# A change to a kernel

A Trainium2 kernel in raw Bass. Each change is traced through the code before it is run; then its result is given, and at the end why.

## The inputs

From the reference program:

~~~python
D_MODEL = 1024
BATCH = 1
SEQ = 512
DEPTH = 1
PLE_DIM = 256
D_MIX = D_MODEL
W_GRP = D_MIX // 4
N_HEADS_GRP = 4
HEAD_DIM = W_GRP // N_HEADS_GRP
GMLP_CHUNK = 128
RGLRU_CONV = 4
RGLRU_C = 8.0
HGRN_CHUNK = 64
POOL_WINDOWS = (2, 4, 8, 16)
D_FF = 2816
FFN_CONV = 3
EPS = 1e-6
COLS_A = 2 * W_GRP
COLS_B = 2 * W_GRP
COLS_C = 4 * W_GRP
COLS_D = W_GRP
OFF_B = COLS_A
OFF_C = OFF_B + COLS_B
OFF_D = OFF_C + COLS_C
D_PROJ = OFF_D + COLS_D
DEPTH_2 = 2
HEAD_DIM_2 = 64
ATTN_Q_HEADS = 8
ATTN_KV_HEADS = 2
ATTN_GROUP = ATTN_Q_HEADS // ATTN_KV_HEADS
ATTN_WIDTH = ATTN_Q_HEADS * HEAD_DIM_2
ATTN_KV_WIDTH = ATTN_KV_HEADS * HEAD_DIM_2
WINDOW = 128
ATTN_BLOCK = 128
RWKV_HEADS = 8
RWKV_WIDTH = RWKV_HEADS * HEAD_DIM_2
DECAY_LORA = 64
ICLR_LORA = 64
GATE_LORA = 128
RWKV_SIZES = (RWKV_WIDTH, RWKV_WIDTH, RWKV_WIDTH, DECAY_LORA, ICLR_LORA, GATE_LORA)
RWKV_COLS = sum(RWKV_SIZES)
RWKV_LN_EPS = 64e-5
RET_HEADS = 8
RET_WIDTH = RET_HEADS * HEAD_DIM_2
RET_CHUNK = 128
def setup_inputs(seed=0):
    out = dict(first_inputs(seed))
    for name, value in second_inputs(seed + 1).items():
        if name != "x":
            out[name + "_2"] = value
    return out
def setup_inputs(seed=0):
    import zlib
    import numpy as np
    out = dict(_drawn_inputs(seed))
    spreads = {}
    factors = {'a_ln_g': 8.0,
     'a_ln_b': 7.787,
     'b_ba': 8.0,
     'b_bx': 8.0,
     'c_norm_g': 5.286,
     'norm2_g': 2.71,
     'norm3_g': 26.327,
     'attn_q_norm_g_2': 8.0,
     'attn_k_norm_g_2': 8.0,
     'attn_sinks_2': 147.906,
     'rwkv_w2_2': 8.0,
     'rwkv_a0_2': 3.614,
     'rwkv_k_k_2': 7.183,
     'rwkv_k_a_2': 5.912,
     'rwkv_lnx_g_2': 6.065,
     'rwkv_lnx_b_2': 5.984,
     'norm2_g_2': 2.706}
    for name, (base, spread) in spreads.items():
        noise = np.random.default_rng([zlib.crc32(name.encode()), seed]).standard_normal(out[name].shape)
        drawn = base * np.exp(spread * noise) if base else spread * noise
        out[name] = jnp.asarray(drawn.astype(out[name].dtype))
    for name, factor in factors.items():
        out[name] = (out[name] * factor).astype(out[name].dtype)
    return out
~~~

## The kernel

This version passes the check below. Parts that the changes do not touch are left out, as marked.

~~~python
from contextlib import ExitStack
import numpy as np
import concourse.bass as bass
from concourse import mybir
F32, F32R, U32 = mybir.dt.float32, mybir.dt.float32r, mybir.dt.uint32
ACT, ALU = mybir.ActivationFunctionType, mybir.AluOpType
AX = mybir.AxisListType
P = 128
T = 512
NT = T // P
D = 1024
DC = D // P
LAYERS = 2
HD = 64
CH = 64
FFC = 2816 // P
PARTS = (8, 8, 6)
EPS = 1e-6
LN_EPS = 64e-5
# ... lines 20 to 23 left out
RW_PAIRS, RET_PAIRS, AT_PAIRS = 7, 8, 3
LAYER_PAIRS = RW_PAIRS + RET_PAIRS + AT_PAIRS + O_PAIRS + X_OUT + FFN_PAIRS
G_N1, G_N2, G_N3, G_FIN, G_L = 0, 1, 2, 3, 4
V_MU, V_W0, V_A0, V_KK, V_KA, V_RK, V_LNG, V_LNB, V_GQ, V_GK, V_SINK = 0, 14, 18, 22, 26, 30, 34, 38, 42, 43, 44
# ... lines 28 to 30 left out
def shape_constants():
# ... lines 32 to 37 left out
    c["eps"] = np.tile(np.array([EPS, LN_EPS]), (P, 1))
# ... lines 39 to 78 left out
def build(nc, dram, out):
    ctx = ExitStack()
    with ctx:
        at = [16512]
        def place(name, shape, dt=F32, offset=None):
            n = 4 * int(np.prod(shape))
            if offset is None:
                offset = at[0]
                at[0] += (n + 31) // 32 * 32
            return nc.alloc_sbuf_tensor_at(name, [P, *shape], dt, offset=offset), offset
        x, _ = place("x", (DC, T))
        xg_hi, _ = place("xg_hi", (DC, T), F32R)
        xg_lo, _ = place("xg_lo", (DC, T), F32R)
        junk, _ = place("junk", (1,))
        raw, _ = place("raw", (2, DC * P))
        w_hi, _ = place("w_hi", (2, DC * P), F32R)
        w_lo, _ = place("w_lo", (2, DC * P), F32R)
        rstd, _ = place("rstd", (T,))
        sumsq, _ = place("sumsq", (T,))
        K = {}
        for name, shape in KEEP:
            K[name], _ = place(name, shape)
        base = at[0]
        for name, shape in FIRST:
            K[name], _ = place(name, shape, U32 if name == "hgmask" else F32)
        z, _ = place("z", (18, T))
        y_hi, _ = place("y_hi", (DC, T), F32R)
        y_lo, _ = place("y_lo", (DC, T), F32R)
        m1 = {}
        for name, shape in (("ta", (2, T)), ("tb", (2, T)), ("tc", (2, T)), ("td", (2, T + 16)), ("te", (2, T)), ("tf", (2, T)),
                            ("tg", (2, T)), ("th", (2, T))):
            m1[name], _ = place("m1_" + name, shape)
        att, _ = place("att", (2, 2, 4, P))
        sml, _ = place("sml", (64,))
        S1, _ = place("S1", (2, P))
        assert at[0] <= 229376, at[0]
        at[0] = base
        for name, shape in RWKV:
            K[name], _ = place(name, shape)
        end = at[0]
        at[0] = base
        for name, shape in RETAT:
            K[name], _ = place(name, shape)
        at[0] = max(end, at[0])
# ... lines 123 to 126 left out
        y1_hi, _ = place("y1_hi", (4, T), F32R, offset=rw_at)
        y1_lo, _ = place("y1_lo", (4, T), F32R, offset=rw_at + C4)
        z_at, _ = place("z_at", (6, T), offset=rw_at + 2 * C4)
        y2_hi, _ = place("y2_hi", (4, T), F32R, offset=rt_at)
        y2_lo, _ = place("y2_lo", (4, T), F32R, offset=rt_at + C4)
        hid_hi, _ = place("hid_hi", (DC, T), F32R, offset=rt_at)
        hid_lo, _ = place("hid_lo", (DC, T), F32R, offset=rt_at + 2 * C4)
        emb_at = base + 24 * 1024
        emb_hi, _ = place("emb_hi", (2, T), F32R, offset=emb_at)
        emb_lo, _ = place("emb_lo", (2, T), F32R, offset=emb_at + C4 // 2)
        emb, _ = place("emb", (2, T), F32, offset=emb_at + C4)
        assert emb_at + 3 * C4 // 2 <= rt_at and base + 4 * sum(int(np.prod(shape)) for _, shape in FIRST) <= emb_at
        rw = {}
        for name, shape in (("AR", (4, 2, P)), ("bon", (4, P)), ("sq", (4, P)), ("tokB", (T,)),
                            ("tokK", (T,)), ("tokV", (T,)), ("tokA", (T,)), ("W", (T,)), ("U", (T,)), ("S", (4, P)),
                            ("pc", (4, 2))):
            rw[name], _ = place("rw_" + name, shape)
        lo_at, hi_at = at[0], at[0] + 2 * C4
# ... lines 145 to 147 left out
        for k, name in enumerate(("G", "X", "Y", "TL")):
# ... lines 149 to 151 left out
        assert hi_at + 2 * C4 <= 229376, hi_at
        at[0] = scratch
        mixed, _ = place("mixed", (DC, T))
        ffn = {}
        for name in ("sq", "t", "act", "h"):
            ffn[name], _ = place("ffn_" + name, (T,))
        mixer = at[0]
        for name, shape in (("pad", (2, T + 2)), ("cv", (2, T))):
            ffn[name], _ = place("ffn_" + name, shape)
        rstd_fin, sumsq_fin = ffn["cv"][:, 0, :], ffn["cv"][:, 1, :]
        at[0] = mixer
        rt = {}
        for name, shape in (("t1", (4, P)), ("t2", (4, P)), ("qr", (4, P)), ("kr", (4, P)), ("qx", (4, P)),
# ... lines 165 to 178 stand in the diff
            return ctx.enter_context(nc.semaphore(name))
        raw_in = [sem(f"raw_in{s}") for s in range(2)]
        w_split = [sem(f"w_split{s}") for s in range(2)]
        hi_done = [sem(f"hi_done{s}") for s in range(2)]
        slot_done = [sem(f"slot_done{s}") for s in range(2)]
# ... lines 184 to 190 left out
        pool_turn, act_turn, pe_turn, dve_turn = sem("pool_turn"), sem("act_turn"), sem("pe_turn"), sem("dve_turn")
        s1 = {n: sem("b1_" + n) for n in (
            "z", "vT", "iev", "act1", "vn", "wm", "sv", "conv", "ri", "sig", "la", "ea", "mlt", "scan", "hx", "hl", "lf", "lv",
            "ex", "qk", "sc", "scev", "kh", "khT", "khv", "o", "kv", "st", "on", "os", "osq", "pool", "dwy", "sqr",
            "gel", "sil")}
        s2 = {n: sem("rw_" + n) for n in (
            "z", "lora_in", "lora", "pre", "sig", "kkr", "nrm_in", "nrm", "rn", "root", "L", "exp", "opk", "ops", "tr", "tok",
            "sc", "scev", "g1", "x", "xev", "tl", "y", "yi", "xg", "xgev", "w", "wev", "ah", "ahev", "u", "uev", "sread", "st", "stev", "yo",
            "ysb", "ysum", "yc", "ysq", "yvar", "yroot", "done")}
# ... lines 200 to 206 stand in the diff
            return ap.unsqueeze(2).to_broadcast([ap.shape[0], ap.shape[1], n])
        def mid(ap, n):
            return ap.unsqueeze(1).to_broadcast([ap.shape[0], n, ap.shape[1]])
        def r3(ap, k):
            return ap.rearrange("p (a b) -> p a b", a=k)
        def bits(ap):
            return ap.bitcast(F32)
        def tile_of(t, a, k, n):
            return t[:, a:a + k, bass.ts(n, P)]
        block = ctx.enter_context(nc.Block())
        @block.sync
        def _(sp):
            def load(pairs, names, I0, index=None, from_pair=0):
                def one(i):
                    for s in range(2):
                        src = dram[names[s]] if index is None else dram[names[s]][index]
                        n = src.shape[-1]
                        sp.wait_ge(w_split[s], I0 + i + 1)
                        sp.sem_inc(pe_turn, 1)
                        sp.dma_start(raw[:, s, 0:n], src[i + from_pair, s] if len(src.shape) == 4 else src[i + from_pair]).then_inc(raw_in[s], 16)
                with sp.Fori(0, pairs) as i:
# ... lines 228 to 243 left out
            with sp.Fori(0, LAYERS) as l:
                I = B1_PAIRS + l * LAYER_PAIRS
                sp.dma_start(K["vec2"][:], dram["vec2"][l]).then_inc(layer_in, 16)
                for name, _ in RWKV:
                    sp.dma_start(K[name][:], dram[name][l] if len(dram[name].shape) > 1 + len(dict(RWKV)[name]) else dram[name]).then_inc(layer_in, 16)
                for n, name in ((RW_PAIRS, "w2_rw"), (RET_PAIRS, "w2_ret"), (AT_PAIRS, "w2_at")):
                    load(n, (name, name), I, l); I = I + n
                sp.wait_ge(s2["done"], l * NT + NT)
                sp.sem_inc(pe_turn, 1)
# ... lines 253 to 264 left out
        def _(pool):
            for s in range(2):
                pool.sem_inc(w_split[s], 1)
            def split(pairs, widths, I0):
                with pool.Fori(0, pairs) as i:
                    for s in range(2):
# ... lines 271 to 278 left out
                        nc.gpsimd.tensor_tensor(w_lo[:, s, 0:n], raw[:, s, 0:n], bits(w_hi[:, s, 0:n]),
                                                ALU.subtract).then_inc(w_split[s], 1)
# ... lines 281 to 295 left out
        def _(pe):
# ... lines 297 to 301 left out
            def slot(s, I, a, chunks):
                hi, lo = a
                pe.wait_ge(w_split[s], I + 2)
                pe.wait_ge(acc_free[s], I + 1)
                pe.sem_inc(pe_turn, 1)
                n = len(chunks)
                for m, v in ((0, hi), (0, lo), (1, hi)):
                    w = (w_hi, w_lo)[m]
                    for k, c in enumerate(chunks):
                        last = mm(acc[s][:], w[:, s, k * P:(k + 1) * P], v[:, c, :], v is hi and m == 0 and k == 0, m == 1 and k == n - 1)
                    if v is lo:
                        last.then_inc(hi_done[s], 1)
                last.then_inc(slot_done[s], 1)
            def late(s, I, a, chunks, ready, count, order=None):
                pe.wait_ge(w_split[s], I + 2)
                pe.wait_ge(acc_free[s], I + 1)
                pe.sem_inc(pe_turn, 1)
                n = len(chunks)
                for i, k in enumerate(order or range(n)):
                    w, c = slice(k * P, (k + 1) * P), chunks[k]
                    pe.wait_ge(ready, count + i + 1)
                    pe.sem_inc(pe_turn, 1)
# ... lines 324 to 337 left out
            def slots(pairs, I0, a, chunks):
                with pe.Fori(0, pairs) as i:
                    for s in range(2):
                        slot(s, I0 + i, a, chunks)
            xg, hid, yy, em = (xg_hi, xg_lo), (hid_hi, hid_lo), (y_hi, y_lo), (emb_hi, emb_lo)
            y1, y2, four = (y1_hi, y1_lo), (y2_hi, y2_lo), range(4)
            full = range(DC)
            def stats(count):
                pe.wait_ge(sumsq_ready, count)
                pe.sem_inc(pe_turn, 1)
# ... lines 348 to 357 left out
            def head_sums(o, v):
                return mm(o, K["headones"][:], v, True, True)
# ... lines 360 to 366 left out
            def transposed(b, src):
# ... lines 368 to 371 left out
                last.then_inc(s1["vT"], 1)
# ... lines 373 to 401 left out
            count = 0
            for lev in range(8):
                pe.wait_ge(s1["qk"], lev + 1)
                for half in range(2):
                    if count >= 2:
                        pe.wait_ge(s1["scev"], count - 1)
# ... lines 408 to 417 left out
                    last.then_inc(s1["sc"], 1)
# ... lines 419 to 430 left out
            for n in range(NT):
# ... lines 432 to 447 left out
                last.then_inc(s1["kv"], 1)
# ... lines 449 to 463 left out
            with pe.Fori(0, LAYERS) as l:
# ... lines 465 to 467 left out
                pe.sem_inc(pe_turn, 1)
                pe.wait_ge(layer_in, load_wait * (1 + len(RWKV)) * (l + 1))
                pe.sem_inc(pe_turn, 1)
                with pe.Fori(0, NT) as n:
                    it, F = l * NT + n, I + 2 * n
                    def after(name, k, per=1):
                        pe.wait_ge(s2[name], it * per + k)
                        pe.sem_inc(pe_turn, 1)
# ... lines 476 to 484 left out
                    head_sums(bank[1][:], rw["bon"][:].rearrange("p a b -> p (a b)")).then_inc(s2["nrm"], 1)
# ... lines 486 to 492 left out
                            nc.tensor.transpose(bank[b][:, j * P:(j + 1) * P], rw[src][:, j, :], K["ident"][:])
# ... lines 494 to 496 left out
                    for h in range(8):
# ... lines 498 to 504 left out
                        mm(b[:, 2 * P:4 * P], rw["KT"][r, j, :], ar, True, True).then_inc(s2["sc"], 1)
# ... lines 506 to 512 left out
                    for lev in range(1, 6):
# ... lines 514 to 522 left out
                        for half in range(2):
# ... lines 524 to 529 left out
                            last.then_inc(s2["xg"], 1)
# ... lines 531 to 539 left out
                    for c in range(2):
# ... lines 541 to 559 left out
                        for j in range(4):
                            js = slice(j * P, (j + 1) * P)
# ... lines 562 to 565 left out
                        j, p = h // 2, h % 2
                        o = bank[0][p * HD:(p + 1) * HD, j * P:(j + 1) * P]
                        last = mm(o, rw["U"][:, h * HD:(h + 1) * HD], rw["SC"][:, h, 1, :], False, h == 7, True)
                    last.then_inc(s2["yo"], 1)
                    after("ysb", 1)
                    head_sums(r3(bank[2][:], 4), tile_of(z_rw, 4, 4, n)).then_inc(s2["ysum"], 1)
# ... lines 572 to 578 stand in the diff
                pe.sem_inc(pe_turn, 1)
                with pe.Fori(0, NT) as n:
                    it, F = l * NT + n, I + 2 * n
                    def after(name, k, per=1):
                        pe.wait_ge(s3[name], it * per + k)
                        pe.sem_inc(pe_turn, 1)
                    pe.wait_ge(s3["z"], l + 1)
                    after("rev", 1, 2)
                    mm(bank[0][:], K["swap"][:], tile_of(z_rt, 0, 4, n), True, True)
                    mm(bank[1][:], K["swap"][:], tile_of(z_rt, 4, 4, n), True, True).then_inc(s3["sw"], 1)
                    after("vf", 1)
                    for j in range(4):
                        last = nc.tensor.transpose(bank[5][:, j * P:(j + 1) * P], rt["o"][:, j, :], K["ident"][:])
                    last.then_inc(s3["vT"], 1)
                    slot(0, F, xg, full)
                    after("rot", 1)
                    for p in range(2):
                        r = slice(p * HD, (p + 1) * HD)
                        for j in range(4):
                            mm(bank[2 + p][:, j * P:(j + 1) * P], rt["kr"][r, j, :], rt["qr"][r, j, :], True, True)
                    for j in range(4):
                        last = nc.tensor.transpose(bank[4][:, j * P:(j + 1) * P], rt["kr"][:, j, :], K["ident"][:])
                    last.then_inc(s3["sc"], 1)
                    slot(1, F, y1, four)
                    after("kz", 1)
                    after("vt", 1)
                    for j in range(4):
                        js = slice(j * P, (j + 1) * P)
# ... lines 607 to 611 left out
                    for j in range(4):
                        js = slice(j * P, (j + 1) * P)
                        last = mm(bank[1][:, js], rt["kz"][:, js], rt["vt"][:, js], True, True)
                    last.then_inc(s3["o"], 1)
                    after("osb", 1)
                    head_sums(bank[5][:], rt["sq"][:].rearrange("p a b -> p (a b)")).then_inc(s3["osum"], 1)
                    slot(0, F + 1, xg, full)
                    slot(1, F + 1, y1, four)
                I = I + 2 * NT
                pe.wait_ge(s3["done"], l * NT + NT)
                pe.sem_inc(pe_turn, 1)
                with pe.Fori(0, NT) as n:
                    it, F = l * NT + n, I + 2 * n
# ... lines 625 to 652 stand in the diff
                        j, p = h // 2, h % 2
# ... lines 654 to 660 stand in the diff
                pe.sem_inc(pe_turn, 1)
                with pe.Fori(0, DC) as j:
                    slot(0, I + j, xg, full)
                    slot(1, I + j, y1, four)
                I = I + DC
                hid0 = FFC + l * (DC + FFC)
# ... lines 667 to 669 left out
        def _(dve):
# ... lines 671 to 673 left out
            def tt(o, a, b, op=ALU.mult):
                return v.tensor_tensor(o, a, b, op)
            def done(s, I):
                dve.wait_ge(slot_done[s], I + 2)
            def splitted(hi, lo, src):
                v.tensor_copy(hi, src)
                dve.drain()
                return tt(lo, src, bits(hi), ALU.subtract)
            def norm_chunk(j, gain):
                v.tensor_scalar(ffn["t"][:], x[:, j, :], gain, None, ALU.mult)
                tt(ffn["sq"][:], x[:, j, :], x[:, j, :])
# ... lines 685 to 688 left out
                tt(xg_lo[:, j, :], ffn["t"][:], bits(xg_hi[:, j, :]), ALU.subtract).then_inc(xg_ready, 1)
# ... lines 690 to 696 left out
            def add_to_x(I0, gain=None, final=False):
# ... lines 698 to 700 left out
                with dve.Fori(0, X_OUT) as i:
                    for s in range(2):
                        j = 2 * i + s
                        done(s, I0 + i)
                        tt(x[:, j, :], x[:, j, :], acc[s][:], ALU.add).then_inc(acc_free[s], 1)
# ... lines 706 to 717 left out
            def swiglu(I, pre0, gain):
                for k, n in enumerate(PARTS):
                    with dve.Fori(0, n) as i:
# ... lines 721 to 723 left out
                        scaled(1, I + i, ffn["sq"][:]).then_inc(acc_free[1], 1)
# ... lines 725 to 732 left out
            def ms(ap, val=0.0):
                return v.memset(ap, val)
# ... lines 735 to 887 left out
            def chosen(lev):
                for half in range(2):
                    dve.wait_ge(s1["sc"], 2 * lev + half + 1)
# ... lines 891 to 895 left out
            for lev in range(7):
# ... lines 897 to 903 left out
                if lev == 1:
                    dve.wait_ge(s1["vT"], 2)
                decayed(lev)
                dve.sem_inc(s1["qk"], 1)
                if lev > 0:
                    chosen(lev - 1)
            dve.sem_inc(s1["qk"], 1)
# ... lines 911 to 958 left out
            for n in range(NT):
                dve.wait_ge(s1["kv"], n + 1)
# ... lines 961 to 1069 left out
            vec2 = K["vec2"]
            def pcol(k, n=4):
                return vec2[:, k:k + n]
            with dve.Fori(0, LAYERS) as l:
# ... lines 1074 to 1097 left out
                def after(name, it, k, per=1):
                    dve.wait_ge(s2[name], it * per + k)
                def say(name, k=1):
                    dve.drain()
                    dve.sem_inc(s2[name], k)
# ... lines 1103 to 1118 left out
                def rwkv_tile(n, before):
                    it, F = l * NT + n, I + 2 * n
                    def take(s, k):
                        scaled(s, F + k, z_rt[:, bass.ds(4 * n + 2 * k + s, 1), :].rearrange("p a b -> p (a b)")).then_inc(acc_free[s], 1)
# ... lines 1123 to 1152 left out
                    v.tensor_scalar(rw["sq"][:], r3(bank[0][:], 4), 1e-24, None, ALU.max)
# ... lines 1154 to 1188 left out
                    for lev in range(1, 6):
# ... lines 1190 to 1193 left out
                        for half in range(2):
                            after("y", it, 2 * (lev - 1) + half + 1, 10)
                            tt(rw["Y"][:, 4 * half:4 * half + 4], r3(bank[3 + half][:], 4), mid(K["ident"][:], 4), ALU.add)
                            say("yi")
                    if before is not None:
                        gated(before)
                    for c in range(2):
                        after("sread", it, c + 1, 2)
                        tt(rw["S"][:], rw["S"][:], bc(rw["pc"][:, :, c], P))
                        dve.drain()
                        after("st", it, c + 1, 2)
                        for p in range(2):
                            r = slice(p * HD, (p + 1) * HD)
                            tt(rw["S"][r, :, r], rw["S"][r, :, r], r3(bank[1][r, :], 4)[:, :, r], ALU.add)
                        say("stev")
                    after("yo", it, 1)
                    dve.sem_inc(dve_turn, 1)
                    v.tensor_copy(zk, r3(bank[0][:], 4))
                    say("ysb")
                    after("ysum", it, 1)
                    v.scalar_tensor_tensor(zk, r3(bank[2][:], 4), -1.0 / HD, zk, ALU.mult, ALU.add)
                    dve.drain()
                    tt(r3(rw["U"][:], 4), zk, zk)
                    say("ysq")
                rwkv_tile(0, None)
                with dve.Fori(1, NT) as n:
                    rwkv_tile(n, n - 1)
                normalised(NT - 1)
# ... lines 1222 to 1230 stand in the diff
                    dve.drain()
                    dve.sem_inc(o_gate, 1)
                def branch(i, first, dst):
                    dve.wait_ge(o_sig, l * O_PAIRS + i + 1)
                    done(1, first + i)
                    tt(dst, acc[1][:], ffn["act"][:]).then_inc(acc_free[1], 1)
                    dve.drain()
                O = I
                dve.wait_ge(retat_in, load_wait * len(RETAT) * (l + 1))
                ms(rt["R"][:])
                dve.drain()
                dve.sem_inc(s3["z"], 1)
                with dve.Fori(0, NT) as n:
                    it = l * NT + n
                    def after(name, k, per=1):
                        dve.wait_ge(s3[name], it * per + k)
                    def say(name, k=1):
                        dve.drain()
                        dve.sem_inc(s3[name], k)
                    say("rev")
                    cosn, sinn = (mid(K[k][:, bass.ts(n, P)], 4) for k in ("cos", "sin"))
                    for a, dst in ((0, "qr"), (4, "kr")):
                        tt(rt["t1"][:], tile_of(z_rt, a, 4, n), cosn)
# ... lines 1254 to 1261 left out
                    gate(2 * n, O)
                    after("sc", 1)
                    for p in range(2):
                        tt(rt["ST"][:, p], r3(bank[2 + p][:], 4), K["dmat"][:, p])
                    tt(r3(rt["kz"][:], 8), r3(bank[4][:], 8), bc(K["zeta"][:], HD))
                    say("kz")
                    branch(2 * n, O, mixed[:, 2 * n, :])
                    after("o", 1)
                    v.tensor_copy(rt["o"][:], r3(bank[0][:], 4))
                    dve.drain()
                    tt(rt["sq"][:], rt["o"][:], rt["o"][:])
                    say("osb")
                    tt(rt["R"][:], rt["R"][:], bc(K["cdecay"][:], P))
                    dve.drain()
                    for p in range(2):
                        r = slice(p * HD, (p + 1) * HD)
                        tt(rt["R"][r, :, r], rt["R"][r, :, r], r3(bank[1][r, :], 4)[:, :, r], ALU.add)
                    say("rev")
                    after("root", 1)
                    tt(rt["o"][:], rt["o"][:], rt["sq"][:])
                    dve.drain()
                    after("silu", 1)
                    tt(rt["o"][:], rt["o"][:], rt["gs"][:])
                    dve.drain()
                    splitted(tile_of(y2_hi, 0, 4, n), tile_of(y2_lo, 0, 4, n), rt["o"][:])
# ... lines 1287 to 1296 stand in the diff
                        dve.wait_ge(s4[name], it * per + k)
                    def add_branch(k):
                        j = 2 * n + k
                        branch(DC + j, O, ffn["sq"][:])
                        tt(mixed[:, j, :], mixed[:, j, :], ffn["sq"][:], ALU.add)
                        dve.drain()
# ... lines 1303 to 1348 stand in the diff
                    v.tensor_copy(an["o"][:], r3(bank[4][:], 4))
                    dve.drain()
                    splitted(tile_of(y1_hi, 0, 4, n), tile_of(y1_lo, 0, 4, n), an["o"][:])
                    say("done")
                with dve.Fori(0, DC) as j:
                    gate(2 * DC + j, O)
                    branch(2 * DC + j, O, ffn["h"][:])
                    tt(ffn["h"][:], ffn["h"][:], mixed[:, j, :], ALU.add)
# ... lines 1357 to 1363 left out
                ms(rstd_fin, 1.0)
# ... lines 1365 to 1367 left out
        def _(act):
            def fn(o, i, f, **kw):
                return nc.scalar.activation(o, i, f, **kw)
            def rsqrt(o, sums, n, eps=None):
                if eps is None:
                    fn(o, sums, ACT.Ln)
                else:
                    fn(o, sums, ACT.Ln, scale=1.0 / n, bias=K["eps"][:, eps:eps + 1])
                act.drain()
                return fn(o, o, ACT.Exp, scale=-0.5)
            def log_table():
                fn(junk[:], K["eps"][:, 0:1], ACT.Ln)
            def roots(count):
                act.wait_ge(stat_ready, count)
                act.sem_inc(act_turn, 1)
                rsqrt(rstd[:], bank[5][:], D, 0).then_inc(root_ready, 1)
            def gates(n, pre0, f, src="t"):
                with act.Fori(0, n) as i:
                    act.wait_ge(h_pre, pre0 + i + 1)
                    act.sem_inc(act_turn, 1)
# ... lines 1388 to 1397 left out
            fn(lp[2], lp[1], ACT.Exp).then_inc(s1["ea"], 1)
# ... lines 1399 to 1406 left out
            act.wait_ge(s1["vT"], 1)
# ... lines 1408 to 1419 left out
            fn(inv, inv, ACT.Exp, scale=-1.0).then_inc(s1["scan"], 1)
            act.wait_ge(s1["lv"], 1)
            ag = sml[:, 48:56].rearrange("p (n c) -> p n c", n=NT)
            rsqrt(sml[:, 0:4], ag[:, :, 1], 1, 0).then_inc(s1["sqr"], 1)
            act.wait_ge(s1["hx"], 1)
            fn(m1["tb"][:], m1["tb"][:], ACT.Sqrt, scale=2.0).then_inc(s1["hl"], 1)
# ... lines 1426 to 1429 left out
            fn(m1["tf"][:], m1["tf"][:], ACT.Ln, bias=1.0).then_inc(s1["sil"], 1)
            act.wait_ge(s1["z"], 6)
            fn(z[:, 6:8, :], z[:, 6:8, :], ACT.Silu)
            act.wait_ge(s1["vT"], 2)
# ... lines 1434 to 1438 left out
            for lev in range(7):
                act.wait_ge(s1["ex"], lev + 1)
                e = m1[("ta", "tf")[lev % 2]]
                fn(e[:], e[:], ACT.Exp).then_inc(s1["hl"], 1)
            act.wait_ge(s1["ex"], 8)
            fn(m1["tf"][:], m1["td"][:, :, 0:T], ACT.Exp)
            fn(m1["ta"][:], m1["ta"][:], ACT.Exp).then_inc(s1["hl"], 1)
# ... lines 1446 to 1454 left out
            with act.Fori(0, LAYERS) as l:
                roots(2 * l + 5)
                act.wait_ge(s2["z"], l + 1)
                act.sem_inc(act_turn, 1)
                fn(z_rw[0:HD, 12, :], z_rw[0:HD, 12, :], ACT.Tanh)
                fn(z_rw[:, 13, :], z_rw[:, 13, :], ACT.Sigmoid).then_inc(s2["lora_in"], 1)
                with act.Fori(0, NT) as n:
                    it = l * NT + n
                    def after(name, k, per=1):
                        act.wait_ge(s2[name], it * per + k)
                        act.sem_inc(act_turn, 1)
# ... lines 1466 to 1472 left out
                    fn(rw["Dl"][:], rw["Dl"][:], ACT.Exp, scale=-DECAY).then_inc(s2["exp"], 1)
                    log_table()
                    after("rn", 1)
                    rsqrt(rw["sq"][:], rw["sq"][:], 1).then_inc(s2["root"], 1)
                    after("tr", 1)
                    fn(rw["tokB"][:], bank[0][:], ACT.Copy)
                    fn(rw["tokK"][:], bank[1][:], ACT.Copy)
                    fn(rw["tokV"][:], bank[2][:], ACT.Copy)
                    fn(rw["tokA"][:], bank[5][:], ACT.Copy).then_inc(s2["tok"], 1)
                    for half in range(2):
                        after("x", half + 1, 2)
                        fn(rw["X"][:, 4 * half:4 * half + 4], r3(bank[half][:], 4), ACT.Copy).then_inc(s2["xev"], 1)
                    for lev in range(1, 6):
                        for half in range(2):
                            after("xg", 2 * (lev - 1) + half + 1, 10)
                            if lev < 5:
                                fn(rw["X"][:, 4 * half:4 * half + 4], r3(bank[half][:], 4), ACT.Copy)
                            fn(rw["G"][:, 4 * half:4 * half + 4], r3(bank[(2, 5)[half]][:], 4), ACT.Copy).then_inc(s2["xgev"], 1)
                    after("w", 1)
                    fn(rw["W"][:], bank[3][:], ACT.Copy).then_inc(s2["wev"], 1)
                    after("ah", 1)
                    fn(rw["bon"][:], r3(bank[5][:], 4), ACT.Copy).then_inc(s2["ahev"], 1)
                    for c in range(2):
                        cs = slice(c * CH, (c + 1) * CH)
                        after("u", c + 1, 2)
                        fn(rw["U"][cs, :], bank[(4, 3)[c]][cs, :], ACT.Copy).then_inc(s2["uev"], 1)
                    log_table()
                    after("yvar", 1)
                    rsqrt(rw["U"][:], bank[5][:], HD, 1).then_inc(s2["yroot"], 1)
                def gate_sigmoid(i):
# ... lines 1503 to 1508 stand in the diff
                    it = l * NT + n
                    def after(name, k, per=1):
                        act.wait_ge(s3[name], it * per + k)
                        act.sem_inc(act_turn, 1)
                    after("rev", 1, 2)
                    fn(rt["o"][:], tile_of(z_rt, 12, 4, n), ACT.Copy).then_inc(s3["vf"], 1)
                    fn(rt["gs"][:], tile_of(z_rt, 8, 4, n), ACT.Silu).then_inc(s3["silu"], 1)
                    after("vT", 1)
                    fn(rt["vt"][:], bank[5][:], ACT.Copy).then_inc(s3["vt"], 1)
                    gate_sigmoid(2 * n)
# ... lines 1519 to 1549 stand in the diff
                roots(2 * l + 6)
                gates(FFC, FFC + PE_PAIRS + l * FFC, ACT.Silu)
def slots(w, order=None):
    k, n = w.shape[0] // P, w.shape[1] // P
    s = w.reshape(k, P, n, P).transpose(2, 1, 0, 3)
    if order is not None:
        s = s[np.asarray(order)]
    return np.ascontiguousarray(s).reshape(-1, 2, P, k * P)
# ... lines 1558 to 1561 left out
def block_diagonal(w):
    o = np.zeros((P, 2, P), w.dtype)
    for h in range(4):
        p = slice((h % 2) * HD, (h % 2 + 1) * HD)
        o[p, h // 2, p] = w[h]
    return o
def lay_out(a):
# ... lines 1569 to 1580 left out
    def ffn(name, up, down):
        pairs, at = slots(up, both), 0
# ... lines 1583 to 1602 left out
    for l in range(LAYERS):
# ... lines 1604 to 1614 left out
        gate, up = slots(w["w_ffn_gate"]).reshape(FFC, P, DC * P), slots(w["w_ffn_up"]).reshape(FFC, P, DC * P)
        pairs, at = np.stack([gate, up], 1), 0
# ... lines 1617 to 1643 left out
~~~

## The check

Each version is built for the chip and then run in the instruction-level simulator with its race detector on. The run must end, and the outputs must be finite and agree with the reference within bounds. A version can fail by a data race, a semaphore race, a deadlock, NaN or inf, wrong values, a read of memory that it has not written, or a refusal by the build. The simulator fills memory that was never written with NaN and refuses most reads of bytes that still belong to an earlier tile. The race detector takes semaphore waits and drains, with what follows from them, as order. Queue order serves between TensorE's matmuls and transposes, except in the row-tile case below; on another engine it does not order a compute instruction's write after an earlier compute instruction's read, whatever the distance. It also counts as data races, when nothing orders them, two engines on one PSUM bank and 32-partition quadrant, reads included; two matmuls from different row tiles of one tiling mode into one bank and quadrant; and two Pool instructions in which different Q7 cores both read or both write the same 16 partitions, the cores being counted from each operand's start partition. A wait on an engine's compute instruction covers its earlier compute instructions. Most reads of SBUF or PSUM bytes last written under another tensor's name are refused, padding included.

## Change 1, to the kernel above

~~~diff
--- before.py
+++ after.py
@@ -165,14 +165,19 @@
                             ("kz", (T,)), ("vt", (T,)), ("R", (4, P)), ("o", (4, P)), ("ST", (2, 4, P)), ("sq", (4, P)),
                             ("gs", (4, P))):
             rt[name], _ = place("rt_" + name, shape)
+        end_rt = at[0]
+        at[0] = mixer
+        an = {}
+        for name, shape in (("q", (4, P)), ("kw", (2, 2 * P)), ("v", (2, P)), ("s", (2, 4, 2 * P)), ("pT", (8, 2, P)), ("o", (4, P)), ("mx", (8,)),
+                            ("nm", (8,)), ("sum", (8,)), ("es", (8,))):
+            an[name], _ = place("an_" + name, shape)
+        at[0] = max(end_rt, at[0])
+        an["k"], _ = place("an_k", (2, P + T))
         assert at[0] <= 229376, at[0]
         at[0] = mixer
-        an = {}
-        for name, shape in (("sq", (5, P)), ("rs", (5, P)), ("q", (4, P)), ("k", (2, 2, P)), ("v", (2, P)), ("vf", (P,)),
-                            ("s", (2, 4, 2 * P)), ("pT", (8, 2, P)), ("o", (4, P)), ("mx", (8,)), ("nm", (8,)),
-                            ("sum", (8,)), ("es", (8,))):
-            an[name], _ = place("an_" + name, shape)
-        assert at[0] <= 229376, at[0]
+        an["rs"], _ = place("an_rs", (4, T))
+        an["sq"], _ = place("an_sq", (5, T))
+        assert at[0] <= end_rt, at[0]
         acc = [ctx.enter_context(nc.psum_tensor(f"acc{s}", [P, T], F32)) for s in range(2)]
         bank = [ctx.enter_context(nc.psum_tensor(f"bank{s}", [P, T], F32)) for s in range(6)]
         def sem(name):
@@ -200,7 +205,7 @@
         s3 = {n: sem("rt_" + n) for n in (
             "z", "sw", "vf", "vT", "rot", "sc", "st", "ktr", "kz", "vt", "o", "rev", "osb", "osum", "root", "silu", "done")}
         s4 = {n: sem("an_" + n) for n in (
-            "z", "vT", "sq", "ss", "root", "qk", "sc", "s", "mx", "p", "pn", "pT", "pTe", "o", "done", "dup")}
+            "sq", "ss", "root", "kn", "qc", "sc", "mx", "p", "pn", "pT", "pTe", "o", "done")}
         o_gate, o_sig = sem("o_gate"), sem("o_sig")
         load_wait = 16
         def bc(ap, n):
@@ -572,7 +577,24 @@
                     after("ysq", 1)
                     head_sums(bank[5][:], rw["U"][:]).then_inc(s2["yvar"], 1)
                 I = I + RET_PAIRS
-                slots(AT_PAIRS, I, xg, full); I = I + AT_PAIRS
+                for i in range(AT_PAIRS):
+                    for s in range(2):
+                        slot(s, I + i, xg, full)
+                    if i > 0:
+                        pe.wait_ge(s4["sq"], AT_PAIRS * l + i)
+                        pe.sem_inc(pe_turn, 1)
+                        for c in range(2 * i - 2, 2 * i):
+                            last = head_sums(bank[c][:], an["sq"][:, c, :])
+                        last.then_inc(s4["ss"], 1)
+                I = I + AT_PAIRS
+                pe.wait_ge(s4["sq"], AT_PAIRS * l + AT_PAIRS)
+                pe.sem_inc(pe_turn, 1)
+                head_sums(bank[4][:], an["sq"][:, 4, :])
+                for n in range(NT):
+                    last = nc.tensor.transpose(bank[5][:, n * P:(n + 1) * P], z_at[:, 5, n * P:(n + 1) * P], K["ident"][:])
+                last.then_inc(s4["ss"], 1)
+                pe.wait_ge(s4["root"], AT_PAIRS * l + AT_PAIRS)
+                pe.sem_inc(pe_turn, 1)
                 pe.wait_ge(s2["done"], l * NT + NT)
                 pe.sem_inc(pe_turn, 1)
                 pe.wait_ge(retat_in, load_wait * len(RETAT) * (l + 1))
@@ -625,28 +647,23 @@
                     def after(name, k, per=1):
                         pe.wait_ge(s4[name], it * per + k)
                         pe.sem_inc(pe_turn, 1)
-                    after("sq", 1)
-                    head_sums(bank[0][:], an["sq"][:, 0:4, :].rearrange("p a b -> p (a b)"))
-                    head_sums(bank[1][:, 0:P], an["sq"][:, 4, :]).then_inc(s4["ss"], 1)
-                    nc.tensor.transpose(bank[5][:, 0:P], an["vf"][:], K["ident"][:]).then_inc(s4["vT"], 1)
-                    slot(0, F, xg, full)
-                    after("qk", 1)
-                    after("dup", 1)
+                    after("qc", 1)
                     for p in range(2):
                         r = slice(p * HD, (p + 1) * HD)
                         for j in range(4):
                             last = mm(bank[2 * p + j // 2][:, (j % 2) * 2 * P:(j % 2 + 1) * 2 * P], an["q"][r, j, :],
-                                      an["k"][r, j // 2, :, :].rearrange("p a b -> p (a b)"), True, True)
-                    last.then_inc(s4["sc"], 1)
+                                      an["kw"][r, j // 2, :], True, True)
+                        last.then_inc(s4["sc"], 1)
+                    slot(0, F, xg, full)
                     slot(1, F, y2, four)
                     slot(0, F + 1, xg, full)
-                    after("pn", 1)
-                    for h in range(8):
-                        j, p = h // 2, h % 2
-                        for b in range(2):
-                            last = nc.tensor.transpose(bank[h // 2][:, (2 * p + b) * P:(2 * p + b + 1) * P],
-                                                       an["s"][:, p, j, b * P:(b + 1) * P], K["ident"][:])
-                    last.then_inc(s4["pT"], 1)
+                    for p in range(2):
+                        after("pn", p + 1, 2)
+                        for j in range(4):
+                            for b in range(2):
+                                last = nc.tensor.transpose(bank[2 * p + j // 2][:, (2 * (j % 2) + b) * P:(2 * (j % 2) + b + 1) * P],
+                                                           an["s"][:, p, j, b * P:(b + 1) * P], K["ident"][:])
+                        last.then_inc(s4["pT"], 1)
                     slot(1, F + 1, y2, four)
                     after("pTe", 1)
                     for h in range(8):
@@ -654,7 +671,7 @@
                         kv = h // 4
                         for b in range(2):
                             last = mm(bank[4][p * HD:(p + 1) * HD, j * P:(j + 1) * P], an["v"][:, b, kv * HD:(kv + 1) * HD],
-                                      an["pT"][:, h, b, :], b == 0, b == 1)
+                                      an["pT"][:, 4 * p + j, b, :], b == 0, b == 1)
                     last.then_inc(s4["o"], 1)
                 I = I + 2 * NT
                 pe.wait_ge(s4["done"], l * NT + NT)
@@ -1222,9 +1239,22 @@
                 dve.drain()
                 gated(NT - 1)
                 I = I + RET_PAIRS
-                with dve.Fori(0, AT_PAIRS) as i:
+                ms(an["k"][:, :, 0:P])
+                def normalise_queries(i):
+                    dve.wait_ge(s4["root"], AT_PAIRS * l + i + 1)
+                    for c in (2 * i, 2 * i + 1):
+                        v.scalar_tensor_tensor(z_at[:, c, :], z_at[:, c, :], pcol(V_GQ, 1), an["rs"][:, c, :], ALU.mult, ALU.mult)
+                for i in range(AT_PAIRS):
                     for s in range(2):
                         scaled(s, I + i, z_at[:, 2 * i + s, :]).then_inc(acc_free[s], 1)
+                    dve.drain()
+                    for c in (2 * i, 2 * i + 1):
+                        if c < 5:
+                            tt(an["sq"][:, c, :], z_at[:, c, :], z_at[:, c, :])
+                    dve.drain()
+                    dve.sem_inc(s4["sq"], 1)
+                    if i > 0:
+                        normalise_queries(i - 1)
                 I = I + AT_PAIRS
                 def gate(i, first):
                     scaled(0, first + i, ffn["t"][:]).then_inc(acc_free[0], 1)
@@ -1287,10 +1317,13 @@
                     gate(2 * n + 1, O)
                     branch(2 * n + 1, O, mixed[:, 2 * n + 1, :])
                     say("done")
-                ms(an["k"][:])
+                dve.wait_ge(s4["root"], AT_PAIRS * l + AT_PAIRS)
+                for kv in (1, 0):
+                    r = slice(kv * HD, (kv + 1) * HD)
+                    v.scalar_tensor_tensor(an["k"][r, kv, P:], z_at[r, 4, :], vec2[r, V_GK:V_GK + 1], an["k"][r, 0, P:], ALU.mult, ALU.mult)
                 ms(an["v"][:])
                 dve.drain()
-                dve.sem_inc(s4["z"], 1)
+                dve.sem_inc(s4["kn"], 1)
                 with dve.Fori(0, NT) as n:
                     it = l * NT + n
                     def after(name, k, per=1):
@@ -1303,46 +1336,35 @@
                     def say(name, k=1):
                         dve.drain()
                         dve.sem_inc(s4[name], k)
-                    zqk = tile_of(z_at, 0, 5, n)
-                    tt(an["sq"][:], zqk, zqk)
-                    v.tensor_copy(an["vf"][:], z_at[:, 5, bass.ts(n, P)])
-                    say("sq")
                     v.tensor_copy(an["v"][:, 0, :], an["v"][:, 1, :])
-                    v.tensor_copy(an["k"][:, :, 0, :], an["k"][:, :, 1, :])
-                    dve.drain()
-                    after("vT", 1)
-                    v.tensor_copy(an["v"][:, 1, :], bank[5][:, 0:P])
-                    after("root", 1)
-                    v.scalar_tensor_tensor(an["q"][:], tile_of(z_at, 0, 4, n), pcol(V_GQ, 1), an["rs"][:, 0:4, :], ALU.mult, ALU.mult)
-                    for kv in range(2):
-                        r = slice(kv * HD, (kv + 1) * HD)
-                        v.scalar_tensor_tensor(an["k"][r, kv, 1, :], z_at[r, 4, bass.ts(n, P)], vec2[r, V_GK:V_GK + 1], an["rs"][r, 4, :],
-                                               ALU.mult, ALU.mult)
-                    say("qk")
-                    gate(DC + 2 * n, O)
-                    after("sc", 1)
+                    dve.drain()
+                    v.tensor_copy(an["v"][:, 1, :], z_at[:, 5, bass.ts(n, P)])
                     mask = K["atmask"][:, n, :]
                     for p in range(2):
+                        hs = slice(4 * p, 4 * p + 4)
+                        after("sc", p + 1, 2)
                         for b in range(2):
                             v.scalar_tensor_tensor(an["s"][:, p, 2 * b:2 * b + 2, :], r3(bank[2 * p + b][:], 2), HD ** -0.5, mid(mask, 2),
                                                    ALU.mult, ALU.add)
-                    dve.drain()
-                    s8 = an["s"][:].rearrange("p a b c -> p (a b) c")
-                    v.tensor_reduce(an["mx"][:], s8, AX.X, ALU.max)
-                    dve.drain()
-                    tt(an["mx"][:], an["mx"][:], pcol(V_SINK, 8), ALU.max)
-                    dve.drain()
-                    v.tensor_scalar(an["nm"][:], an["mx"][:], -1.0, None, ALU.mult)
-                    tt(an["es"][:], pcol(V_SINK, 8), an["mx"][:], ALU.subtract)
-                    say("mx")
+                        dve.drain()
+                        v.tensor_reduce(an["mx"][:, hs], an["s"][:, p], AX.X, ALU.max)
+                        dve.drain()
+                        tt(an["mx"][:, hs], an["mx"][:, hs], pcol(V_SINK + 4 * p, 4), ALU.max)
+                        dve.drain()
+                        v.tensor_scalar(an["nm"][:, hs], an["mx"][:, hs], -1.0, None, ALU.mult)
+                        tt(an["es"][:, hs], pcol(V_SINK + 4 * p, 4), an["mx"][:, hs], ALU.subtract)
+                        say("mx")
+                    gate(DC + 2 * n, O)
+                    for p in range(2):
+                        hs = slice(4 * p, 4 * p + 4)
+                        after("p", p + 1, 2)
+                        tt(an["sum"][:, hs], an["sum"][:, hs], an["es"][:, hs], ALU.add)
+                        dve.drain()
+                        v.reciprocal(an["sum"][:, hs], an["sum"][:, hs])
+                        dve.drain()
+                        tt(an["s"][:, p], an["s"][:, p], bc(an["sum"][:, hs], 2 * P))
+                        say("pn")
                     add_branch(0)
-                    after("p", 1)
-                    tt(an["sum"][:], an["sum"][:], an["es"][:], ALU.add)
-                    dve.drain()
-                    v.reciprocal(an["sum"][:], an["sum"][:])
-                    dve.drain()
-                    tt(s8, s8, bc(an["sum"][:], 2 * P))
-                    say("pn")
                     gate(DC + 2 * n + 1, O)
                     add_branch(1)
                     after("o", 1)
@@ -1503,6 +1525,19 @@
                     act.wait_ge(o_gate, l * O_PAIRS + i + 1)
                     act.sem_inc(act_turn, 1)
                     fn(ffn["act"][:], ffn["t"][:], ACT.Sigmoid).then_inc(o_sig, 1)
+                def root_of(count, pairs):
+                    act.wait_ge(s4["ss"], AT_PAIRS * l + count)
+                    act.sem_inc(act_turn, 1)
+                    for o, b in pairs:
+                        fn(o, bank[b][:], ACT.Ln, scale=1.0 / HD, bias=K["eps"][:, 0:1])
+                    act.drain()
+                    for o, b in pairs:
+                        last = fn(o, o, ACT.Exp, scale=-0.5)
+                    return last
+                for i in range(2):
+                    root_of(i + 1, [(an["rs"][:, c, :], c) for c in (2 * i, 2 * i + 1)]).then_inc(s4["root"], 1)
+                root_of(3, [(an["k"][:, 0, P:], 4)])
+                fn(z_at[:, 5, :], bank[5][:], ACT.Copy).then_inc(s4["root"], 1)
                 act.wait_ge(s3["z"], l + 1)
                 act.sem_inc(act_turn, 1)
                 with act.Fori(0, NT) as n:
@@ -1519,31 +1554,33 @@
                     after("osum", 1)
                     rsqrt(rt["sq"][:], r3(bank[5][:], 4), HD, 0).then_inc(s3["root"], 1)
                     gate_sigmoid(2 * n + 1)
+                act.wait_ge(s4["kn"], l + 1)
+                act.sem_inc(act_turn, 1)
+                for kv in range(2):
+                    r, q = slice(kv * HD, (kv + 1) * HD), slice((1 - kv) * HD, (2 - kv) * HD)
+                    fn(an["k"][q, kv, P:], an["k"][r, kv, P:], ACT.Copy)
+                act.drain()
                 with act.Fori(0, NT) as n:
                     it = l * NT + n
                     def after(name, k, per=1):
                         act.wait_ge(s4[name], it * per + k)
                         act.sem_inc(act_turn, 1)
-                    after("ss", 1)
-                    rsqrt(an["rs"][:, 0:4, :], r3(bank[0][:], 4), HD, 0)
-                    rsqrt(an["rs"][:, 4, :], bank[1][:, 0:P], HD, 0).then_inc(s4["root"], 1)
-                    after("qk", 1)
-                    for kv in range(2):
-                        r, q = slice(kv * HD, (kv + 1) * HD), slice((1 - kv) * HD, (2 - kv) * HD)
-                        last = fn(an["k"][q, kv, 1, :], an["k"][r, kv, 1, :], ACT.Copy)
-                    last.then_inc(s4["dup"], 1)
+                    fn(an["kw"][:], an["k"][:, :, bass.ds(n * P, 2 * P)], ACT.Copy)
+                    fn(an["q"][:], tile_of(z_at, 0, 4, n), ACT.Copy).then_inc(s4["qc"], 1)
+                    for p in range(2):
+                        after("mx", p + 1, 2)
+                        fn(an["es"][:, 4 * p:4 * p + 4], an["es"][:, 4 * p:4 * p + 4], ACT.Exp)
+                        for h in range(4 * p, 4 * p + 4):
+                            s1h = an["s"][:, p, h % 4, :]
+                            fn(s1h, s1h, ACT.Exp, bias=an["nm"][:, h:h + 1], accum_out=an["sum"][:, h:h + 1])
+                        act.drain()
+                        act.sem_inc(s4["p"], 1)
                     gate_sigmoid(DC + 2 * n)
-                    after("mx", 1)
-                    s8 = an["s"][:].rearrange("p a b c -> p (a b) c")
-                    fn(an["es"][:], an["es"][:], ACT.Exp)
-                    for h in range(8):
-                        last = fn(s8[:, h, :], s8[:, h, :], ACT.Exp, bias=an["nm"][:, h:h + 1], accum_out=an["sum"][:, h:h + 1])
-                    act.drain()
-                    act.sem_inc(s4["p"], 1)
                     gate_sigmoid(DC + 2 * n + 1)
-                    after("pT", 1)
-                    for b in range(4):
-                        last = fn(an["pT"][:, 2 * b:2 * b + 2].rearrange("p a b c -> p (a b c)"), bank[b][:], ACT.Copy)
+                    for p in range(2):
+                        after("pT", p + 1, 2)
+                        for b in (2 * p, 2 * p + 1):
+                            last = fn(an["pT"][:, 2 * b:2 * b + 2].rearrange("p a b c -> p (a b c)"), bank[b][:], ACT.Copy)
                     last.then_inc(s4["pTe"], 1)
                 with act.Fori(0, DC) as i:
                     gate_sigmoid(2 * DC + i)
~~~

### Trace

1. The hunks in order.
   - Placement: `rt` is unchanged. A new `an` (q, kw, v, s, pT, o, mx, nm, sum, es) goes at `mixer`, and `an["k"]` (2, 640) goes after `max(end_rt, at[0])`. `an["rs"]` (4, T) and `an["sq"]` (5, T) go at `mixer`, over `rt`.
   - Semaphores s4: "z", "vT", "qk", "s", "dup" go; "kn", "qc" come.
   - PE: the three AT pairs are unrolled with head sums into bank 0..4 and transposes into bank 5. The attention tile is split by p.
   - DVE: squares and query norm move to the projection stage, key norm comes before the tiles, and softmax is split by p.
   - ACT: `root_of` is new, with `z_at[:, 5, :]` rewritten from bank 5, key duplication once per layer, per-tile `kw` and `q` copies, and the p split.

2. Space. `rt` holds t1, t2, qr, kr, qx, kz, vt, R, o, sq, gs at 2048 bytes and ST at 4096: 11·2048 + 4096 = 26624. The new `an` at `mixer` is 2048+2048+1024+8192+8192+2048+128 = 23680. So `an["k"]` spans mixer+26624..31744. `rs` (8192) and `sq` (10240) end at mixer+18432, under `end_rt`, so the second assert holds. The old `an` needed 29312, so the end of `an` moves up by 2432 bytes. `mixer` rests on KEEP, RWKV and RETAT, whose shapes are left out, so the total against 229376 cannot be formed. This remains a possible refusal.

3. AT projection counts with l=0. PE i=0 runs both slots. At i=1 it runs slots, then `pe.wait_ge(s4["sq"], 1)`, banks 0,1, ss=1. At i=2 it runs slots, waits sq 2, fills banks 2,3, ss=2. Then it waits sq 3, fills banks 4 and 5, ss=3, and waits root 3. DVE i=0 drains squares 0,1 and gives sq=1. At i=1 it gives sq=2, then `normalise_queries(0)` waits root 1. At i=2 it gives sq=3, then waits root 2. Could the root wait starve a slot? Root 1 needs ss 1, which needs the slots of i=1, whose accumulators were freed at i=0. Root 2 needs the slots of i=2, freed by DVE `scaled` at i=1, before its root wait. ACT gives root 1, 2, 3. For l=1 each count starts at 3, all complete by then. No cycle, and each semaphore has one incrementing engine.

4. PSUM at this stage. Do the head sums meet late RWKV readers of banks 0, 2, 5? ACT's last read is `rsqrt(rw["U"][:], bank[5][:], ...)` with yroot. DVE's reads of bank 0 and bank 2 come before `say("ysq")`. The body of `normalised` is left out, so whether it waits yroot is not printed; it needs that value, and a drain stands before `gated(NT - 1)`. The old attention phase shows nothing about this, but PE's first wait is on DVE's sq after those calls. After root 3 PE is free to reuse banks 0..5, since the last bank reader there is ACT's `fn(z_at[:, 5, :], bank[5][:], ACT.Copy)`, which carries the increment and covers earlier ones.

5. Overlay hazards on `rt`. The first DVE write after `normalise_queries(1)` is `ms(rt["R"][:])`. R sits at mixer+14336..16384, which is exactly square chunk 3. PE read it before ss 2, and DVE waited root 2, so that is ordered. DVE's own unretired reads are of `rs` chunks 2,3 at 4096..8192, where `qr` and `kr` go; the `dve.drain()` after the memset retires them first. ACT writes `rt["o"]` at 16384, which is square chunk 4, read by PE before ss 3, which ACT waited. `rt["vt"]` at 12288 is chunk 2, closed by ss 2.

6. Is `ms(an["k"][:, :, 0:P])` right behind `gated(NT - 1)` a write over an unretired read? The start of `scratch` and the body of `gated` are left out. `gated(before)` runs after the next tile's level loop and before its S updates, while the matrices of that tile are live, which speaks against sources in those bytes. Not fully closable from the printed lines.

7. Keys. ACT's third root writes `an["k"][:, 0, P:]`, 512 wide as bank 4 is. It lies beyond `end_rt`, so retention does not touch it. DVE runs kv=1 first: rows 64..127 read slot 0 and write slot 1; then kv=0 rows 0..63 multiply in place. Both SBUF inputs and the scalar start on the same partition, so the quadrant warning of the Trainium skill's VectorE page does not apply. After kn, ACT overwrites rows 64..127 of slot 0, whose root values DVE has already used, and fills rows 0..63 of slot 1. All four halves hold keys and the 0:P columns hold zeros. The window `bass.ds(n * P, 2 * P)` gives n=0 zeros plus block 0, n=2 columns 256..511 (blocks 1,2), n=3 columns 384..639, the end exactly.

8. Values. Each transpose puts block n as tokens by features in bank 5 columns n·128. ACT writes that over `z_at[:, 5, :]` after ss 3, hence after PE's reads. DVE takes it with `z_at[:, 5, bass.ts(n, P)]`, after root 3. It copies v1 to v0, drains, then fills v1. PE's read of v from the previous tile was covered by `after("o", 1)`; this tile's read follows pn.

9. Scores. `mm(bank[2 * p + j // 2]...)` gives row tile p=0 banks 0,1 and p=1 banks 2,3, so no two row tiles share a bank. DVE reads banks 0,1 after sc 2·it+1 while PE writes 2,3: disjoint. `kw` and `q` for tile n+1 are written after ACT waited mx of tile n, which followed PE's score matmuls. PE writes banks 0..3 again only after pTe. Tile 0's `q` and `kw` lie over `rt` t1 and t2, ordered by kn.

10. Softmax halves. Index 4p+j is used for mx, nm, es and sum, and `pcol(V_SINK + 4 * p, 4)` matches the old (a b) order. At tile 0 mx reaches 1, 2; at tile 3, 7 and 8; waits for p use the same counts. `s` is rewritten after the next sc, which follows PE's transposes. ACT's `act.drain()` precedes the p increment, covering the accumulator outputs. DVE drains between sum, reciprocal and multiply.

11. Transposes of probabilities. Could PE write banks 0,1 while DVE still reads scores? pn for p=0 comes after both halves' scores are consumed. ACT copies banks 0,1 while PE fills 2,3, different banks. Bank 2p+j//2, slot j%2 lands at pT[4p+j], which is what the output matmul reads, with value head j//2 = h//4.

12. Cycle check in the tile. DVE mx1, mx2, then `gate(DC + 2 * n, O)` needs slot(0, F), which PE issues after both sc. PE's slot(0, F+1) needs that gate; pn comes after the gate and after p, and ACT gives p before its first gate sigmoid. `add_branch(0)` needs slot(1, F), issued before PE's pn wait. PE's slot(1, F+1) needs the branch's release. ACT's second sigmoid precedes its pT wait, and DVE's second gate does not depend on pT. The chain advances for n=0, 1 and 3 alike.

13. Weighing. The riskiest new access is the root overlay on `rt`, closed by `dve.drain()` after `ms(rt["R"][:])` and by the root 2 wait. Values, indices and counts agree throughout. What remains are the unformed space total, with the end of `an` 2432 bytes higher, and the unprinted bodies of `normalised` and of `gated` before the new memset. Neither shows a fault in the printed lines, so the forecast is a pass.

Verdict before the run: it passes the check (chance of passing: 77 in 100).

### Result

The version passed the check.

## Why change 1 passed

A near version failed with a data race:

~~~text
RaceCondition: Single-core race (core 0)
READ(an_k_174) without proper synchronization with prior op WRITE(an_k_174) which is Activation instruction #286, but this READ is only synchronized with Activation instructions through #285.
Prior Instruction I-8220 : ACT Activation out=[dt.float32@an_k_174_set+82048:[[1280, 64], [1, 512]]] in=[dt.float32@an_k_174_set+128:[[1280, 64], [1, 512]], 0, 1, 0] func=ActivationFunctionType.Copy 
Current Instruction I-8233 : ACT Activation out=[dt.float32@an_kw_165_set:[[512, 128], [1, 512]]] in=[dt.float32@an_k_174_set:R[Activation_tmp_8231][[1280, 128], [640, 2], [1, 256]], 0, 1, 0] func=ActivationFunctionType.Copy 
~~~

From that version to this one:

~~~diff
--- before.py
+++ after.py
@@ -206,5 +206,5 @@
             "z", "sw", "vf", "vT", "rot", "sc", "st", "ktr", "kz", "vt", "o", "rev", "osb", "osum", "root", "silu", "done")}
         s4 = {n: sem("an_" + n) for n in (
-            "sq", "ss", "root", "kn", "dup", "qc", "sc", "mx", "p", "pn", "pT", "pTe", "o", "done")}
+            "sq", "ss", "root", "kn", "qc", "sc", "mx", "p", "pn", "pT", "pTe", "o", "done")}
         o_gate, o_sig = sem("o_gate"), sem("o_sig")
         load_wait = 16
@@ -641,6 +641,4 @@
                     slot(1, F + 1, y1, four)
                 I = I + 2 * NT
-                pe.wait_ge(s4["dup"], l + 1)
-                pe.sem_inc(pe_turn, 1)
                 pe.wait_ge(s3["done"], l * NT + NT)
                 pe.sem_inc(pe_turn, 1)
@@ -1561,6 +1559,6 @@
                 for kv in range(2):
                     r, q = slice(kv * HD, (kv + 1) * HD), slice((1 - kv) * HD, (2 - kv) * HD)
-                    last = fn(an["k"][q, kv, P:], an["k"][r, kv, P:], ACT.Copy)
-                last.then_inc(s4["dup"], 1)
+                    fn(an["k"][q, kv, P:], an["k"][r, kv, P:], ACT.Copy)
+                act.drain()
                 with act.Fori(0, NT) as n:
                     it = l * NT + n
~~~

The fragile place is the start of ACT's attention loop. For each layer, two Copy activations duplicate the keys into the other partition half of `an["k"]`. The same engine then reads `an["k"]` through `fn(an["kw"][:], an["k"][:, :, bass.ds(n * P, 2 * P)], ACT.Copy)`. `act.drain()` between them keeps this right.

In the near version `last.then_inc(s4["dup"], 1)` stood there, and only PE waited on `dup`, so nothing held ACT's own read. The message names that pair. I-8220 writes from element 82048 = 64·1280 + 128, so it is the kv=0 copy into rows 64..127 of slot 0. I-8233 reads `an_k` into `an_kw` while synchronized only through #285, and the write is #286.

The rule comes from the check: waits and drains give order, and ACT's issue order does not. The Trainium skill's VectorE page agrees in kind: a ScalarE accumulator output used as the next op's `scale` is read stale without a semaphore. That page does not measure this Copy pair.

PE's `dup` wait can go because its score matmuls read `an["kw"]`, and they wait on `qc`, which the `q` copy after the `kw` copy raises.

On a chip. No chip run of this version is shown, and a pass in the simulator leaves that open.

The trace in hindsight. The forecast was right, but the trace passed over the deciding line. Step 7 follows the duplication and the `bass.ds` window without asking what orders the two on ACT. Step 13 ranks the root overlay as riskiest. The only ACT drain the trace names, in step 10, is the one before the `p` increment.

Step 9, "PE writes banks 0..3 again only after pTe", is false: the probability transposes write those banks after `pn`, before `pTe`, as step 11 says.

Step 4, "PE's first wait is on DVE's sq", is false: each `slot` first waits on `w_split` and `acc_free`. The first head sum does follow `sq`.

The pass settles, for the simulator, the unformed space total in step 2 and the left-out `normalised` and `gated` in steps 4 and 6.

To carry over. When a per-tile write becomes one copy ahead of a loop and the same ScalarE engine reads its result, look for a drain or a wait on that engine between them. A semaphore that only another engine awaits does not order the read, unless the reading engine then waits on something that follows from that wait.
